# A change to a kernel

A Trainium2 kernel in raw Bass. Each change is traced through the code before it is run; then its result is given, and at the end why.

## The inputs

From the reference program:

~~~python
D_MODEL = 1024
BATCH = 1
SEQ = 2048
DEPTH = 1
HEAD_DIM = 64
N_HEADS_A = 8
N_HEADS_B = 8
WIDTH_A = N_HEADS_A * HEAD_DIM
WIDTH_B = N_HEADS_B * HEAD_DIM
MIX_WIDTH = WIDTH_A + WIDTH_B
IN_SIZES = (WIDTH_A, WIDTH_A, WIDTH_A, WIDTH_B, WIDTH_B, WIDTH_B, MIX_WIDTH)
IN_COLS = sum(IN_SIZES)
DILATED_CONFIGS = ((128, 1), (512, 4), (2048, 16))
BLK = 128
N_BUCKETS = 32
MAX_DISTANCE = 2048
LN_EPS = 1e-5
DEEPNORM_ALPHA = (2.0 * DEPTH) ** 0.25
DEEPNORM_BETA = (8.0 * DEPTH) ** -0.25
kernel_name = "hybrid_dilated_stickbreaking_deepnorm"
_drawn_inputs = setup_inputs
def setup_inputs(seed: int = 0) -> dict:
    key = jax.random.key(seed)
    ks = jax.random.split(key, 10)
    x = jax.random.normal(ks[0], (BATCH, SEQ, D_MODEL), jnp.float32)
    ln0_g = 1.0 + 0.02 * jax.random.normal(ks[1], (D_MODEL,), jnp.float32)
    ln0_b = 0.02 * jax.random.normal(ks[2], (D_MODEL,), jnp.float32)
    col_scale = np.ones((IN_COLS,), np.float32)
    offs = np.concatenate([[0], np.cumsum(IN_SIZES)])
    col_scale[offs[2]:offs[3]] = DEEPNORM_BETA
    col_scale[offs[5]:offs[6]] = DEEPNORM_BETA
    w_in = (jax.random.normal(ks[3], (DEPTH, D_MODEL, IN_COLS), jnp.float32)
            * (D_MODEL ** -0.5) * jnp.asarray(col_scale))
    w_out = (jax.random.normal(ks[4], (DEPTH, MIX_WIDTH, D_MODEL), jnp.float32)
             * (MIX_WIDTH ** -0.5) * DEEPNORM_BETA)
    b_out = 0.02 * jax.random.normal(ks[5], (DEPTH, D_MODEL), jnp.float32)
    ln_g = 1.0 + 0.02 * jax.random.normal(ks[6], (DEPTH, D_MODEL), jnp.float32)
    ln_b = 0.02 * jax.random.normal(ks[7], (DEPTH, D_MODEL), jnp.float32)
    rel_bias = 0.5 * jax.random.normal(ks[8], (N_BUCKETS, N_HEADS_A), jnp.float32)
    return {"x": x, "ln0_g": ln0_g, "ln0_b": ln0_b, "w_in": w_in, "w_out": w_out,
            "b_out": b_out, "ln_g": ln_g, "ln_b": ln_b, "rel_bias": rel_bias}
def setup_inputs(seed=0):
    import zlib
    import numpy as np
    out = dict(_drawn_inputs(seed))
    spreads = {}
    factors = {'ln0_b': 2.73, 'b_out': 3.228, 'ln_g': 2.74, 'ln_b': 2.868, 'rel_bias': 8.0}
    for name, (base, spread) in spreads.items():
        noise = np.random.default_rng([zlib.crc32(name.encode()), seed]).standard_normal(out[name].shape)
        drawn = base * np.exp(spread * noise) if base else spread * noise
        out[name] = __import__('jax').numpy.asarray(drawn.astype(out[name].dtype))
    for name, factor in factors.items():
        out[name] = (out[name] * factor).astype(out[name].dtype)
    return out
~~~

## The kernel

This version passes the check below. Parts that the changes do not touch are left out, as marked.

~~~python
from contextlib import ExitStack
import numpy as np
import concourse.bass as bass
from concourse import mybir
F32 = mybir.dt.float32
F32R = mybir.dt.float32r
ALU = mybir.AluOpType
ACT = mybir.ActivationFunctionType
T = 2048
D = 1024
DH = 64
HEADS = 8
WIDTH = HEADS * DH
IN_COLS = 6 * WIDTH + 2 * WIDTH
GATE_COL = 6 * WIDTH
P = 128
KD = D // P
TB = T // P
CH = 512
NCH = T // CH
QB = CH // P
# ... lines 22 to 25 left out
TOE = 3 * P
# ... lines 27 to 67 left out
class Memory:
    def __init__(self, nc, stack):
        self.nc, self.stack = nc, stack
        self.semaphores = []
    def sb(self, name, shape, dtype=F32):
        return self.stack.enter_context(self.nc.sbuf_tensor(name, shape, dtype))
    def ps(self, name, shape=(P, CH)):
        return self.stack.enter_context(self.nc.psum_tensor(name, list(shape), F32))
    def ring(self, name, n, shape, dtype=F32):
        return [self.sb(f"{name}{i}", shape, dtype) for i in range(n)]
    def banks(self, name, n):
        return [self.ps(f"{name}{i}") for i in range(n)]
    def sems(self, name, n):
        return [self.sem(f"{name}{i}") for i in range(n)]
    def sem(self, name):
        self.semaphores.append(self.stack.enter_context(self.nc.semaphore(name)))
        return self.semaphores[-1]
SEGMENTS = (("qk", 3 * WIDTH, 2 * WIDTH, 8), ("vb", 5 * WIDTH, 0, 4), ("va", 2 * WIDTH, 0, 4),
            ("gate", GATE_COL + WIDTH, WIDTH, 4), ("qk", 0, 0, 8), ("gate", GATE_COL, 0, 4))
# ... lines 87 to 93 stand in the diff
    X_SLOTS, W_SLOTS, ST_SLOTS, ACC_SLOTS, T_SLOTS, V_SLOTS = 8, 3, 2, 4, 2, 2
    GROUPS = [(t, ch) for ch in range(NCH) for t in range(LEAD)]
    GROUPS += [(t, ch) for t in range(LEAD, W_TILES) for ch in range(NCH)]
# ... lines 97 to 102 stand in the diff
        if kind in ("vb", "va"):
            V_INDEX[n] = len(V_INDEX)
    V_GROUPS = list(V_INDEX)
    STORES = {"qk": 2, "gate": 1, "vb": 1, "va": 6}
    VB_FIRST = next(n for n, kind in enumerate(KIND) if kind == "vb")
    VB_LAST = max(n for n, kind in enumerate(KIND) if kind == "vb")
    def stored_by(n):
        return 16 * sum(STORES[KIND[i]] for i in range(n % ST_SLOTS, n + 1, ST_SLOTS))
    def of_kind(n, kinds):
        return sum(k in kinds for k in KIND[:n + 1])
    with ExitStack() as stack:
        m = Memory(nc, stack)
# ... lines 115 to 123 left out
        st = m.ring("st", ST_SLOTS, [P, 2 * CH])
        vt = m.ring("vt", 2, [P, CH + 2])
        tin = m.ring("tin", 2, [P, CH])
        vend = m.sb("vend", [P, 4, 2, TB])
        vend_t = m.sb("vend_t", [2 * TB, CH])
# ... lines 129 to 132 left out
        x_loaded = m.sems("x_loaded", X_SLOTS)
        col_loaded, toe_loaded = m.sem("col_loaded"), m.sem("toe_loaded")
        ident_step, rb_set = m.sem("ident_step"), m.sem("rb_set")
        stats_done, mv_done, var_done, rstd_done = (m.sem("stats_done"), m.sem("mv_done"), m.sem("var_done"),
                                                    m.sem("rstd_done"))
        xh_done, tp_done = m.sem("xh_done"), m.sem("tp_done")
        full_done, hi_done, lo_done = m.sem("h_full_done"), m.sem("h_hi_done"), m.sem("h_lo_done")
        toe_mm, toe_out, toe_stored = m.sem("toe_mm"), m.sem("toe_out"), m.sem("toe_stored")
        toe_sent, toe_spread = m.sem("toe_sent"), m.sem("toe_spread")
        toe_row_d = nc.dram_tensor("toe_row_d", [3, HEADS, TOE], F32)
        w_first_loaded = m.sems("w_first_loaded", LEAD)
        wa_loaded, wa_stored = m.sems("wa_raw_loaded", A_SLOTS), m.sems("wa_stored", A_SLOTS)
        wa_hi_done, wa_split, h_stored = m.sem("wa_hi_done"), m.sem("wa_split"), m.sem("h_stored")
        w_loaded, w_hi_done, w_split = m.sem("w_loaded"), m.sem("w_hi_done"), m.sem("w_split")
        proj_done = m.sem("proj_done")
        first_done, second_done = m.sem("first_done"), m.sem("second_done")
        vt_done, tin_done, vtp_done = m.sem("vt_done"), m.sem("tin_done"), m.sem("vtp_done")
        vend_hi, vend_done, vend_tp, vend_copied = (m.sem("vend_hi"), m.sem("vend_done"), m.sem("vend_tp"),
# ... lines 151 to 157 stand in the diff
            return x_sb[2 * (a % A_SLOTS) + part][:].rearrange("p (k c) -> p k c", k=KD)
        def raw_of(t):
# ... lines 160 to 165 stand in the diff
                if n >= X_SLOTS:
                    sp.wait_ge(tp_done, KD * ((n - X_SLOTS) // QB + 1))
                sp.dma_start(x_sb[n % X_SLOTS][:], x[n * P:(n + 1) * P, :]) \
                    .then_inc(x_loaded[n % X_SLOTS], 16)
            def load_w(t):
                if t >= LEAD:
                    sp.wait_ge(w_split, t)
                done = w_first_loaded[t] if t < LEAD else w_loaded
                sp.dma_start(raw_of(t), w_tiles[t]).then_inc(done, 16)
            def load_wa(a):
                if a == 0:
                    sp.wait_ge(toe_stored, 16 * 12)
                if a >= A_SLOTS:
                    sp.wait_ge(wa_stored[a % A_SLOTS], 32 * (a // A_SLOTS))
                sp.dma_start(wa_slot(a, 0), w_tiles[W_TILES + a]).then_inc(wa_loaded[a % A_SLOTS], 16)
            def store_wa(a):
                sp.wait_ge(wa_split, a + 1)
                for part in range(2):
                    sp.dma_start(wa_d[a, part], wa_slot(a, 1 - part)).then_inc(wa_stored[a % A_SLOTS], 16)
            def store_h(i):
# ... lines 186 to 213 stand in the diff
                load_w(t)
            load_x(4)
            load_x(5)
            sp.wait_ge(w_split, 2)
            load_x(6)
            sp.wait_ge(w_split, 3)
            load_x(7)
            load_w(LEAD)
            for g in range(1, NCH):
                if g + 1 < NCH:
# ... lines 224 to 233 stand in the diff
                    sp.dma_start(rb[0:N_BUCKETS, :], rel_bias).then_inc(toe_loaded, 16)
                    sp.wait_ge(tp_done, STEPS)
                    for c in range(3):
                        sp.dma_start(x_sb[c][0:N_BUCKETS + 1, 0:TOE], onehot[:, c * TOE:(c + 1) * TOE]) \
                            .then_inc(toe_loaded, 16)
# ... lines 239 to 245 stand in the diff
                    if n == place - 4:
                        load_wa(a)
                    if n == place + 1:
                        store_wa(a)
                if n == VB_LAST + 3:
                    sp.wait_ge(vend_copied, 1)
                    for a in range(2):
# ... lines 253 to 265 stand in the diff
            pool.wait_ge(rb_set, 1)
            pool.memset(rb[:], MASKED).then_inc(rb_set, 1)
            pool.memset(ident[:], 0.0).then_inc(ident_step, 1)
            pool.wait_ge(ident_step, 1)
            pool.affine_select(out=ident[:], in_=ident[:], compare_op=ALU.not_equal, fill=1.0,
                               base=0, pattern=[[-1, P]], channel_multiplier=1) \
                .then_inc(ident_step, 1)
            for n in range(TB):
                pool.wait_ge(mv_done, n + 1)
                pool.tensor_scalar(rstd[:, n:n + 1], mv[:, n, 1:2], EPS, None, ALU.add) \
# ... lines 276 to 279 left out
            pool.wait_ge(toe_out, 3)
            for c in range(3):
                pool.dma_start(toe_row_d[c], x_sb[3 + c][0:HEADS, 0:TOE]).then_inc(toe_sent, 16)
            pool.wait_ge(toe_sent, 16 * 3)
            PAIRED = [(c, h) for c in range(3) for h in range(0, HEADS, 2)]
            for first_of in range(0, len(PAIRED), X_SLOTS):
                some = PAIRED[first_of:first_of + X_SLOTS]
                for i, (c, h) in enumerate(some):
                    pool.dma_start(x_sb[i][:, 0:2 * TOE], toe_row_d[c, h:h + 2, :].rearrange("h u -> (h u)")
                                   .partition_broadcast(P)).then_inc(toe_spread, 16)
                pool.wait_ge(toe_spread, 16 * (first_of + len(some)))
                for i, (c, h) in enumerate(some):
                    pool.dma_start(toe_d[c, h:h + 2, :, :].rearrange("h p u -> p h u"),
                                   x_sb[i][:, 0:2 * TOE].rearrange("p (h u) -> p h u", h=2)).then_inc(toe_stored, 16)
                pool.wait_ge(toe_stored, 16 * (first_of + len(some)))
        @block.tensor
        def _(pe):
# ... lines 297 to 313 left out
            def wait_acc(n):
# ... lines 315 to 318 left out
                else:
                    pe.wait_ge(second_done, n + 1)
            def transpose_values(n):
                v = V_INDEX[n]
                pe.wait_ge(tin_done, v + 1)
                if v == 0:
                    pe.wait_ge(toe_out, 3)
                if v >= V_SLOTS:
                    pe.wait_ge(second_done, V_GROUPS[v - V_SLOTS] + 1)
# ... lines 328 to 334 left out
            for s in range(STEPS):
                g, k = divmod(s, KD)
                pe.wait_ge(lo_done, s + 1)
                for t in range(LEAD):
                    n = LEAD * g + t
                    if k == 0:
                        if g == 0:
                            pe.wait_ge(w_split, t + 1)
# ... lines 343 to 347 left out
            for n in range(MAIN, len(GROUPS)):
                t, ch = GROUPS[n]
                if ch == 0:
                    pe.wait_ge(w_split, t + 1)
# ... lines 352 to 354 left out
                if n == MAIN + 3:
                    pe.wait_ge(toe_loaded, 16 * 4)
                    for c in range(3):
                        pe.matmul(toe_ps[c][0:HEADS, 0:TOE], rb[:], x_sb[c][0:N_BUCKETS + 1, 0:TOE],
                                  start=True, stop=True).then_inc(toe_mm, 1)
# ... lines 360 to 368 left out
        def _(act):
            with nc.allow_non_contiguous_dma("two short vectors"):
                act.dma_start(g_col[:], ln_g.rearrange("(k p) -> p k", p=P)).then_inc(col_loaded, 16)
                act.dma_start(b_col[:], ln_b.rearrange("(k p) -> p k", p=P)).then_inc(col_loaded, 16)
            def high_w(t):
# ... lines 374 to 377 left out
                if t >= W_SLOTS:
                    act.wait_ge(proj_done, max(n for n, (u, _) in enumerate(GROUPS) if u == t - W_SLOTS) + 1)
                act.activation(w_hi[w_slot(t)][:], raw_of(t), ACT.Copy).then_inc(w_hi_done, 1)
            def normed(s):
# ... lines 382 to 386 left out
                act.activation(h_hi[g][:, k, :], tp[s % T_SLOTS][:], ACT.Copy).then_inc(hi_done, 1)
            def first(n):
                kind = KIND[n]
                if n >= ST_SLOTS:
                    act.wait_ge(st_stored[n % ST_SLOTS], stored_by(n - ST_SLOTS))
                if kind in ("vb", "va"):
                    v = V_INDEX[n]
                    act.wait_ge(vtp_done, v + 1)
                    dst = st[n % ST_SLOTS][:].bitcast(F32R).rearrange("p (q x) -> p q x", x=2 * DH)
                    src = vtp[v % V_SLOTS][:].rearrange("p (q d) -> p q d", d=DH)
                    act.activation(dst[:, :, 0:DH], src, ACT.Copy).then_inc(first_done, 1)
                    return
                act.wait_ge(proj_done, n + 1)
                hi = st[n % ST_SLOTS][:, 0:CH]
                if kind == "qk":
                    act.activation(hi.bitcast(F32R), acc[n % ACC_SLOTS][:], ACT.Copy).then_inc(first_done, 1)
# ... lines 403 to 426 left out
            for n in range(MAIN, len(GROUPS)):
# ... lines 428 to 436 left out
                if n == MAIN + 3:
                    act.wait_ge(toe_mm, 3)
                    for c in range(3):
                        act.activation(x_sb[3 + c][0:HEADS, 0:TOE], toe_ps[c][0:HEADS, 0:TOE], ACT.Copy,
                                       scale=1.0 / SCALE).then_inc(toe_out, 1)
                if n in A_AT:
                    a = A_AT.index(n)
                    act.wait_ge(wa_loaded[a % A_SLOTS], 16 * (a // A_SLOTS + 1))
                    act.activation(wa_slot(a, 1).bitcast(F32R), wa_slot(a, 0), ACT.Copy).then_inc(wa_hi_done, 1)
                if n == VB_LAST + 2:
                    act.wait_ge(vend_tp, 1)
                    act.activation(vend_t[:], tp[0][0:2 * TB, :], ACT.Copy).then_inc(vend_copied, 1)
        @block.vector
        def _(dve):
            def moments(n):
# ... lines 452 to 457 left out
                dve.bn_aggr(mv[:, n, :], stats[n % 2][:]).then_inc(mv_done, 1)
            def normalise(n):
                dve.wait_ge(rstd_done, n + 1)
                dve.tensor_scalar(x_sb[n % X_SLOTS][:], x_sb[n % X_SLOTS][:], mv[:, n, 0:1],
                                  rstd[:, n:n + 1], ALU.subtract, ALU.mult).then_inc(xh_done, 1)
            def low_w(t):
                dve.wait_ge(w_hi_done, t + 1)
                dve.tensor_tensor(w_lo[w_slot(t)][:], raw_of(t), w_hi[w_slot(t)][:].bitcast(F32),
                                  ALU.subtract).then_inc(w_split, 1)
# ... lines 467 to 471 left out
            def second(n):
                kind = KIND[n]
                dve.wait_ge(first_done, n + 1)
                if kind in ("vb", "va"):
                    v = V_INDEX[n]
                    dst = st[n % ST_SLOTS][:].rearrange("p (q x) -> p q x", x=2 * DH)
                    src = vtp[v % V_SLOTS][:].rearrange("p (q d) -> p q d", d=DH)
                    dve.tensor_tensor(dst[:, :, DH:2 * DH].bitcast(F32R), src, dst[:, :, 0:DH],
                                      ALU.subtract).then_inc(second_done, 1)
                    return
                hi, lo = st[n % ST_SLOTS][:, 0:CH], st[n % ST_SLOTS][:, CH:2 * CH]
# ... lines 483 to 486 left out
                last.then_inc(second_done, 1)
# ... lines 488 to 535 left out
            for n in range(MAIN, len(GROUPS)):
                t, ch = GROUPS[n]
                if ch == 2 and t + 1 < W_TILES:
# ... lines 539 to 543 left out
                if n not in V_INDEX:
                    second(n)
                if n in A_AT:
                    a = A_AT.index(n)
# ... lines 548 to 554 stand in the diff
    def __init__(self, nc, stack, h_hi, h_lo):
        m = Memory(nc, stack)
        hi, lo = h_hi[:].rearrange("p k c -> p (k c)"), h_lo[:].rearrange("p k c -> p (k c)")
        self.k_both, self.q_hi2, self.q_lo0 = [hi[:, 0:T]], [hi[:, T:2 * T]], [lo[:, 0:T]]
        self.bias = [lo[:, T + 6 * P * i:T + 6 * P * (i + 1)].bitcast(F32).rearrange("p (c u) -> p c u", c=3)
                     for i in range(2)]
        self.qk_loaded, self.bias_loaded = m.sems("a_qk_loaded", 2), m.sems("bias_loaded", 2)
        self.first_loaded, self.zeros_set = m.sem("a_first_loaded"), m.sem("a_q_zeros_set")
    def add_others(self, nc, stack):
        m = Memory(nc, stack)
        for tiles, name in ((self.k_both, "k_both"), (self.q_hi2, "q_hi2"), (self.q_lo0, "q_lo0")):
# ... lines 566 to 571 left out
    def order(self, pool, c, par, done):
# ... lines 573 to 575 left out
        for dst, src in pairs:
            last = pool.tensor_copy(dst.rearrange("p (r m) -> p r m", r=DILATIONS[c]),
                                    src.bitcast(F32).rearrange("p (m r) -> p r m", r=DILATIONS[c]))
        last.then_inc(done, 1)
    def load_qk(self, sp, qk_hi_d, qk_lo_d, head, par, loaded, cols=slice(0, T)):
        q, k = head * DH, head * DH + WIDTH
        for tile, half, src, row in ((self.k_both, 0, qk_hi_d, k), (self.k_both, DH, qk_lo_d, k),
                                     (self.q_hi2, 0, qk_hi_d, q), (self.q_hi2, DH, qk_hi_d, q),
                                     (self.q_lo0, 0, qk_lo_d, q)):
            sp.dma_start(tile[par][half:half + DH, cols].bitcast(F32), src[bass.ds(row, DH), cols]) \
                .then_inc(loaded, 16)
    def load_bias(self, sp, toe_d, head, par):
        for c in range(3):
# ... lines 589 to 595 stand in the diff
    STEPS = len(UNITS) * QB
    GROUPS = HEADS * NCH
    LAST = [QB * n + QB - 1 for n, (h, g, c) in enumerate(UNITS) if c == 0]
    TRANSPOSE_LAG, HIGH_LAG, LOW_LAG, VALUES_LAG = 8, 8, 8, 11
    W_SLOTS, W_IN, Z_SLOTS, T_SLOTS, PART_SLOTS, Q_SLOTS = 12, 4, 2, 2, 4, 3
    Q_ROW, K_ROW = 2 * WIDTH, 3 * WIDTH
    A_GROUPS = A_TILES * NCH
    A_STEPS = A_GROUPS * KD * 3
    FIRST = KD * 3
# ... lines 605 to 611 left out
    def deal():
# ... lines 613 to 621 left out
        done, out = 0.227 * FIRST, []
        for v, t in zip(vector, tensor):
            done += max(high * v - t, 0.0)
            out.append(min(A_STEPS, int(done / 0.227 + 0.5)))
# ... lines 626 to 629 left out
    FIRST_FREE = next(n for n in range(GROUPS) if LAST[n] > A_END[A_TILES * (NCH - 1) - 1])
    def a_group(a):
        kind, row, _ = TILES[W_TILES + a % A_TILES]
        return kind, row, a // A_TILES
    A_STORES = [2 if a_group(a)[0] == "qk" else 1 for a in range(A_GROUPS)]
    def a_stored_by(a):
# ... lines 636 to 654 stand in the diff
        zeros = m.sb("zeros", [P, CH])
        ones_above = m.sb("ones_above", [P, CH])
        z_ps, t_ps, o_ps = m.banks("z_ps", Z_SLOTS), m.banks("wt_ps", T_SLOTS), m.banks("o_ps", 2)
        acc = m.banks("proj_a", 2)
        k_loaded = [m.sems(f"kb{par}_loaded", NCH) for par in range(2)]
        dv_loaded = [m.sems(f"dv{par}_loaded", NCH) for par in range(2)]
        q_loaded, gate_loaded = m.sems("qb_loaded", Q_SLOTS), m.sems("b_gate_loaded", 2)
        v_end_loaded = m.sems("v_end_loaded", 2)
        sel_loaded, mask_loaded, sel_done = m.sem("sel_loaded"), m.sem("mask_loaded"), m.sem("sel_done")
        zeros_set, q_zeros_set = m.sem("b_zeros_set"), m.sem("b_q_zeros_set")
        wa_loaded, h_loaded = m.sems("wa_loaded", 2), m.sems("h_loaded", 2)
        a_done, a_first, a_second = m.sem("a_done"), m.sem("a_first"), m.sem("a_second")
        z_done, w_done, scan_done = m.sem("z_done"), m.sem("w_done"), m.sem("scan_done")
# ... lines 668 to 674 stand in the diff
                if h >= 2:
                    sp.wait_ge(z_done, QB_STEPS * (h - 1))
                cols = slice(c * CH, (c + 1) * CH)
                row = K_ROW + h * DH
                sp.dma_start(k_both[h % 2][0:DH, cols].bitcast(F32), qk_hi_d[row:row + DH, cols]) \
                    .then_inc(k_loaded[h % 2][c], 16)
                sp.dma_start(k_both[h % 2][DH:P, cols].bitcast(F32), qk_lo_d[row:row + DH, cols]) \
                    .then_inc(k_loaded[h % 2][c], 16)
            def load_q(n):
                if n >= Q_SLOTS:
                    sp.wait_ge(z_done, LAST[n - Q_SLOTS] + 1)
                h, g = divmod(n, NCH)
                row, cols = Q_ROW + h * DH, slice(g * CH, (g + 1) * CH)
                for dst, src in ((q_hi2[n % Q_SLOTS][0:DH, :], qk_hi_d), (q_hi2[n % Q_SLOTS][DH:P, :], qk_hi_d),
                                 (q_lo0[n % Q_SLOTS][0:DH, :], qk_lo_d)):
                    sp.dma_start(dst.bitcast(F32), src[row:row + DH, cols]).then_inc(q_loaded[n % Q_SLOTS], 16)
# ... lines 691 to 708 left out
            def store_y(n):
                h, g = divmod(n, NCH)
                sp.wait_ge(y_done, n + 1)
                sp.dma_start(y_d[WIDTH + h * DH:WIDTH + (h + 1) * DH, g * CH:(g + 1) * CH], y_sum[n % 2][:]) \
                    .then_inc(y_stored[n % 2], 16)
            def load_wa(a):
                if a >= 2:
                    sp.wait_ge(a_done, a - 1)
                for part, tile in enumerate((wa_hi, wa_lo)):
                    sp.dma_start(tile[a % 2][:].bitcast(F32), wa_d[a % A_TILES, part]).then_inc(wa_loaded[a % 2], 16)
            def load_h(ch, piece):
                sp.wait_ge(a_done, A_TILES * (ch - 1))
# ... lines 721 to 723 left out
                sp.dma_start(tile[:, ks, :].bitcast(F32), h_d[ch - 2, part, :, ks, :]).then_inc(h_loaded[ch % 2], 16)
            def store_a(a):
                kind, row, ch = a_group(a)
                cols = slice(ch * CH, (ch + 1) * CH)
                sp.wait_ge(a_second, a + 1)
                hi, lo = st[a % 2][:, 0:CH], st[a % 2][:, CH:2 * CH]
                if kind == "qk":
                    sp.dma_start(qk_hi_d[row:row + P, cols], hi).then_inc(a_stored[a % 2], 16)
                    sp.dma_start(qk_lo_d[row:row + P, cols], lo).then_inc(a_stored[a % 2], 16)
                else:
                    sp.dma_start(gate_d[row:row + P, cols], lo).then_inc(a_stored[a % 2], 16)
            def load_first(upto):
                cols = slice(0, T - CH) if upto < NCH else slice(T - CH, T)
                stored = A_TILES * (upto - 1) + 4
                sp.wait_ge(a_done, A_TILES * (NCH - 1))
                sp.wait_ge(a_stored[stored % 2], a_stored_by(stored))
# ... lines 740 to 760 left out
            for n in range(GROUPS):
                if n + Q_SLOTS < GROUPS:
                    plan(LAST[n] + 1, load_q, n + Q_SLOTS)
                plan(LAST[n] + VALUES_LAG + 4, store_y, n)
                if n + 2 < GROUPS:
# ... lines 766 to 769 left out
                plan(A_END[a] + 3, store_a, a)
            for ch in (2, 3):
                for piece in range(2 * H_PIECES):
                    plan(A_END[A_TILES * (ch - 1) - 1] + 2 + 2 * piece, load_h, ch, piece)
# ... lines 774 to 782 stand in the diff
            load_k(0, 1)
            load_q(1)
            load_v_end(0)
            load_dv(0, 0)
            load_gate(0)
            load_gate(1)
            for s in range(STEPS + VALUES_LAG + 8):
                for what, args in later.get(s, ()):
# ... lines 791 to 798 stand in the diff
                if n == FIRST_FREE:
                    pool.wait_ge(a_done, A_TILES * (NCH - 1))
                    heads.set_zeros(pool, heads.q_lo0[0])
# ... lines 802 to 807 stand in the diff
                (h, g, c), i = UNITS[n // QB], n % QB
                group = h * NCH + g
                if c == g and i == 0:
                    pe.wait_ge(k_loaded[h % 2][g], 32 * (h // 2 + 1))
                    pe.wait_ge(q_loaded[group % Q_SLOTS], 48 * (group // Q_SLOTS + 1))
# ... lines 813 to 815 left out
                q, k = slice(i * P, (i + 1) * P), slice(c * CH, c * CH + width)
                z = z_ps[n % Z_SLOTS][:, 0:width]
                pe.matmul(z, q_hi2[group % Q_SLOTS][:, q], k_both[h % 2][:, k], start=True, stop=False)
# ... lines 819 to 830 left out
            def values(n):
# ... lines 832 to 843 left out
                cols = slice(first_block(n) * P, CH)
# ... lines 845 to 849 left out
            def project(steps):
                for step in steps:
                    a, rest = divmod(step, KD * 3)
                    k, part = divmod(rest, 3)
                    ch = a // A_TILES
                    if rest == 0:
                        pe.wait_ge(wa_loaded[a % 2], 32 * (a // 2 + 1))
                        if ch >= 2 and a % A_TILES == 0:
# ... lines 858 to 860 left out
                    wt, ht = ((wa_hi, h_hi), (wa_hi, h_lo), (wa_lo, h_hi))[part]
                    last = pe.matmul(acc[a % 2][:], wt[a % 2][:, k, :], ht[ch % 2][:, k, :],
                                     start=rest == 0, stop=rest == KD * 3 - 1)
                    if rest == KD * 3 - 1:
# ... lines 865 to 870 stand in the diff
                    scores(s)
                if 0 <= s - TRANSPOSE_LAG < STEPS:
                    transpose_block(s - TRANSPOSE_LAG)
# ... lines 874 to 876 left out
        @block.scalar
        def _(act):
# ... lines 879 to 885 left out
            def high_part(n):
                cols = slice(first_block(n) * P, CH)
# ... lines 888 to 897 left out
            def first(a):
                act.wait_ge(a_done, a + 1)
                if a >= 2:
                    act.wait_ge(a_stored[a % 2], a_stored_by(a - 2))
                hi = st[a % 2][:, 0:CH]
                if a_group(a)[0] == "qk":
# ... lines 904 to 909 stand in the diff
                if s < STEPS:
                    survive(s)
                for a in range(A_GROUPS):
# ... lines 913 to 916 left out
        @block.vector
        def _(dve):
# ... lines 919 to 933 left out
            def low_part(n):
                cols = slice(first_block(n) * P, CH)
# ... lines 936 to 938 left out
                dve.tensor_tensor(WT_lo[n % PART_SLOTS][:, cols], t_ps[n % T_SLOTS][:, cols],
                                  WT_hi[n % PART_SLOTS][:, cols].bitcast(F32), ALU.subtract).then_inc(lo_done, 1)
            def add_halves(group):
                dve.wait_ge(low_copied, group + 1)
                if group >= 2:
                    dve.wait_ge(y_stored[group % 2], 16 * (group // 2))
                dve.tensor_tensor(y_sum[group % 2][:], o_ps[group % 2][0:DH, :], o_low[group % 2][:],
                                  ALU.add).then_inc(sum_done, 1)
            def second(a):
                dve.wait_ge(a_first, a + 1)
                hi, lo = st[a % 2][:, 0:CH], st[a % 2][:, CH:2 * CH]
                if a_group(a)[0] == "qk":
                    dve.tensor_tensor(lo.bitcast(F32R), acc[a % 2][:], hi, ALU.subtract).then_inc(a_second, 1)
                else:
                    dve.tensor_tensor(lo, acc[a % 2][:], hi, ALU.mult).then_inc(a_second, 1)
# ... lines 954 to 969 left out
def dilated_phase(nc, heads, a_stored, all_stored, b_stored, all_y_stored, qk_hi_d, qk_lo_d, gate_d, va_d, toe_d, ident, y_d):
# ... lines 971 to 999 left out
    NEG_SLOTS, SCORE_SLOTS, PART_SLOTS = 2, 4, 4
    BANKS_AFTER = [[bank for bank in range(OBANKS)
                    if bank in [bank_of(t[0], t[1]) for t in bunch if t[1] % 4 == 3]] for bunch, _ in BUNCHES]
    with ExitStack() as stack:
        m = Memory(nc, stack)
        heads.add_others(nc, stack)
        k_both, q_hi2, q_lo0, bias = heads.k_both, heads.q_hi2, heads.q_lo0, heads.bias
# ... lines 1007 to 1021 left out
        gate = m.sb("gate_a", [P, T])
# ... lines 1023 to 1026 left out
        v_loaded = m.sems("va_loaded", 3)
# ... lines 1028 to 1040 left out
        y_stored = m.sem("a_y_stored")
# ... lines 1042 to 1044 left out
        block = stack.enter_context(nc.Block())
# ... lines 1046 to 1054 left out
        def _(sp):
            def load_values(head, c):
                src = va_d[c][bass.ds(head, 1), :, :, :] if c < 2 else va_d[c][bass.ds(head, 1), :, :]
                src = src.rearrange(("o p n x -> (o p) (n x)", "o (p r) n x -> (o p) (r n x)", "o (p r) x -> (o p) (r x)")[c],
# ... lines 1059 to 1207 left out
        def _(act):
# ... lines 1209 to 1224 left out
            def copy_low(it, par, bank, b):
# ... lines 1226 to 1228 left out
                src = o_ps[n % 2][:].rearrange("p (i a d) -> p i a d", i=4, a=2)
# ... lines 1230 to 1250 left out
        def _(dve):
# ... lines 1252 to 1276 left out
            def add_halves(it, par, bank, b):
                n = par * OBANKS + bank
                dve.wait_ge(low_copied, 2 + at(it, 2 * OBANKS, n + 1))
                src = o_ps[n % 2][:].rearrange("p (i a d) -> p i a d", i=4, a=2)
# ... lines 1281 to 1307 left out
            def apply_gate(pair, ch):
# ... lines 1309 to 1311 left out
                cols = gate[:, ch * CH:(ch + 1) * CH]
                dve.tensor_tensor(cols, y_ps[ch % 2][:], cols, ALU.mult).then_inc(gated, 1)
            def merge_last(ch):
# ... lines 1315 to 1319 left out
                for c in range(3):
                    src = rows[1][:, 0, tiles, 0:DH] if c == 0 else moved[:, c - 1, tiles, 0:DH]
# ... lines 1322 to 1357 left out
        def _(pool):
            def merge(it, par):
# ... lines 1360 to 1364 left out
                for c in range(3):
                    src = rows[par][:, 0, :, 0:DH] if c == 0 else moved[:, c - 1, :, 0:DH]
# ... lines 1367 to 1403 left out
def output_phase(nc, x, mv_all, rstd_all, y_d, w_out, ln0_g, ln0_b, b_out, ln_g, ln_b, out):
# ... lines 1405 to 1407 left out
    with ExitStack() as stack:
# ... lines 1409 to 1422 left out
        mv = m.ring("mv4_", 2, [P, 2])
        rstd = m.ring("rstd4_", 2, [P, 1])
# ... lines 1425 to 1438 left out
        block = stack.enter_context(nc.Block())
        @block.sync
        def _(sp):
# ... lines 1442 to 1454 left out
            def store(n):
                sp.wait_ge(res_done, n + 1)
                sp.dma_start(out[n * P:(n + 1) * P, :], res[n % 2][:]).then_inc(stored[n % 2], 16)
# ... lines 1458 to 1479 left out
            for i in range(2):
                sp.wait_ge(stored[i], 16 * TB // 2)
        @block.gpsimd
        def _(pool):
            pool.memset(neg_half[:], -0.5).then_inc(neg_half_set, 1)
            pool.wait_ge(neg_half_set, 1)
            for n in range(TB):
                pool.wait_ge(mv_done, n + 1)
                pool.tensor_scalar(rstd[n % 2][:], mv[n % 2][:, 1:2], EPS, None, ALU.add).then_inc(var_done, 1)
                pool.wait_ge(var_done, n + 1)
                pool.tensor_tensor(rstd[n % 2][:], rstd[n % 2][:], neg_half[:], ALU.pow).then_inc(rstd_done, 1)
        @block.tensor
        def _(pe):
            def products(n, k):
                for half in range(HALVES):
                    if k == 0 and n >= SLOTS:
                        pe.wait_ge(sum_done, HALVES * (n - SLOTS) + half + 1)
                    cols = slice(half * CH, (half + 1) * CH)
# ... lines 1498 to 1513 left out
        def _(act):
# ... lines 1515 to 1531 left out
            for row in (g_res, b_res):
                act.activation(row[:], row[:], ACT.Copy, scale=ALPHA).then_inc(rows_scaled, 1)
# ... lines 1534 to 1536 left out
        def _(dve):
# ... lines 1538 to 1553 left out
            def add_base(n):
                dve.wait_ge(base_done, n + 1)
                for half in range(HALVES):
                    cols = slice(half * CH, (half + 1) * CH)
                    dve.wait_ge(mm_done, HALVES * n + half + 1)
                    dve.tensor_tensor(u[n % 2][:, cols], acc[(n % SLOTS) * HALVES + half][:],
                                      base[n % SLOTS][:, cols], ALU.add).then_inc(sum_done, 1)
# ... lines 1561 to 1566 left out
                dve.bn_aggr(mv[n % 2][:], stats[n % 2][:]).then_inc(mv_done, 1)
# ... lines 1568 to 1599 left out
def build(nc, x, ln0_g, ln0_b, w_tiles, w_out, b_out, ln_g, ln_b, rel_bias, onehot, selector, mask, out):
    toe_d = nc.dram_tensor("toe_d", [3, HEADS, P, TOE], F32)
    qk_hi_d = nc.dram_tensor("qk_hi_d", [4 * WIDTH, T], F32)
    qk_lo_d = nc.dram_tensor("qk_lo_d", [4 * WIDTH, T], F32)
    gate_d = nc.dram_tensor("gate_d", [2 * WIDTH, T], F32)
    va_d = [nc.dram_tensor("va1_d", [HEADS, P, TB, 2 * DH], F32), nc.dram_tensor("va4_d", [HEADS, CH, NCH, 2 * DH], F32),
            nc.dram_tensor("va16_d", [HEADS, T, 2 * DH], F32)]
    dv_d = nc.dram_tensor("dv_d", [T, HEADS, 2 * DH], F32)
    vend_d = nc.dram_tensor("vend_d", [TB, HEADS, 2, DH], F32)
    y_d = nc.dram_tensor("y_d", [2 * WIDTH, T], F32)
    wa_d = nc.dram_tensor("wa_d", [A_TILES, 2, P, KD, P], F32)
    h_d = nc.dram_tensor("h_d", [2, 2, P, KD, CH], F32)
    with ExitStack() as stack:
        ident = stack.enter_context(nc.sbuf_tensor("ident", [P, P], F32))
        mv = stack.enter_context(nc.sbuf_tensor("mv", [P, TB, 2], F32))
        rstd = stack.enter_context(nc.sbuf_tensor("rstd", [P, TB], F32))
        with ExitStack() as held:
            h_hi = [held.enter_context(nc.sbuf_tensor("h_hi0", [P, KD, CH], F32R))]
            h_lo = [held.enter_context(nc.sbuf_tensor("h_lo0", [P, KD, CH], F32R))]
# ... lines 1619 to 1633 stand in the diff
        output_phase(nc, x, mv, rstd, y_d, w_out, ln0_g, ln0_b, b_out, ln_g, ln_b, out)
def lay_out(x, w_in):
    w = np.asarray(w_in)[0]
    cols = [w[:, c:c + tiles * P] for _, c, _, tiles in SEGMENTS]
    w = np.concatenate(cols, axis=1).reshape(KD, P, len(TILES), P)
    return np.ascontiguousarray(np.asarray(x)[0]), np.ascontiguousarray(w.transpose(2, 1, 0, 3))
def kernel(x, ln0_g, ln0_b, w_in, w_out, b_out, ln_g, ln_b, rel_bias):
    from concourse import bacc
    from concourse.bass_utils import run_bass_kernel_spmd
    x2, w_tiles = lay_out(x, w_in)
# ... lines 1644 to 1659 left out
~~~

## The check

Each version is built for the chip and then run in the instruction-level simulator with its race detector on. The run must end, and the outputs must be finite and agree with the reference within bounds. A version can fail by a data race, a semaphore race, a deadlock, NaN or inf, wrong values, a read of memory that it has not written, or a refusal by the build. The simulator fills memory that was never written with NaN and refuses most reads of bytes that still belong to an earlier tile.

## Change 1, to the kernel above

~~~diff
--- before.py
+++ after.py
@@ -87,7 +87,7 @@
 TILES = [(kind, row + P * j, j) for kind, _, row, tiles in SEGMENTS for j in range(tiles)]
 W_TILES = 20
 A_TILES = len(TILES) - W_TILES
-def front_phase(nc, x, w_tiles, ln_g, ln_b, rel_bias, onehot, toe_d, qk_hi_d, qk_lo_d, gate_d, va_d, dv_d,
+def front_phase(nc, block, x, w_tiles, ln_g, ln_b, rel_bias, onehot, toe_d, qk_hi_d, qk_lo_d, gate_d, va_d, dv_d,
                 vend_d, wa_d, h_d, ident, mv, rstd, h_hi, h_lo):
     LEAD = 3
     STEPS = NCH * KD
@@ -97,6 +97,7 @@
     MAIN = LEAD * NCH
     A_AT, A_SLOTS = (36, 38, 40, 42, 44, 46, 66, 68, 70, 72, 74, 76), 4
     H_FIRST = 26
+    LEFT = 2
     KIND = [TILES[t][0] for t, _ in GROUPS]
     V_INDEX = {}
     for n, kind in enumerate(KIND):
@@ -151,7 +152,6 @@
                                                     m.sem("vend_copied"))
         vend_stored = m.sem("vend_stored")
         st_stored = m.sems("st_stored", ST_SLOTS)
-        block = stack.enter_context(nc.Block())
         def w_slot(t):
             return t % W_SLOTS
         def wa_slot(a, part):
@@ -160,6 +160,37 @@
             if 0 < t < LEAD:
                 return x_sb[X_SLOTS - LEAD + t][:].rearrange("p (k c) -> p k c", k=KD)
             return w_raw[:]
+        def store(sp, n):
+            t, ch = GROUPS[n]
+            kind, row, j = TILES[t]
+            cols = slice(ch * CH, (ch + 1) * CH)
+            sp.wait_ge(second_done, n + 1)
+            done = st_stored[n % ST_SLOTS]
+            hi, lo = st[n % ST_SLOTS][:, 0:CH], st[n % ST_SLOTS][:, CH:2 * CH]
+            if kind == "qk":
+                sp.dma_start(qk_hi_d[row:row + P, cols], hi).then_inc(done, 16)
+                sp.dma_start(qk_lo_d[row:row + P, cols], lo).then_inc(done, 16)
+            elif kind == "gate":
+                sp.dma_start(gate_d[row:row + P, cols], lo).then_inc(done, 16)
+            elif kind == "vb":
+                sp.dma_start(dv_d[cols, 2 * j:2 * j + 2, :].rearrange("(b p) h x -> p b (h x)", p=P),
+                             st[n % ST_SLOTS][:].rearrange("p (b y) -> p b y", b=QB)).then_inc(done, 16)
+            else:
+                src = st[n % ST_SLOTS][:].rearrange("p (b h x) -> p b h x", b=QB, h=2)
+                for hh in range(2):
+                    for dst in (va_d[0][2 * j + hh, :, ch * QB:(ch + 1) * QB, :],
+                                va_d[1][2 * j + hh, :, ch, :].rearrange("(b p) x -> p b x", p=P),
+                                va_d[2][2 * j + hh, cols, :].rearrange("(b p) x -> p b x", p=P)):
+                        sp.dma_start(dst, src[:, :, hh, :]).then_inc(done, 16)
+        def close(sp):
+            for n in range(len(GROUPS) - LEFT, len(GROUPS)):
+                store(sp, n)
+            for slot in range(ST_SLOTS):
+                sp.wait_ge(st_stored[slot], stored_by(len(GROUPS) - ST_SLOTS + slot))
+            sp.wait_ge(vend_stored, 16 * 2)
+            sp.wait_ge(h_stored, 16 * 4)
+            for slot in range(A_SLOTS):
+                sp.wait_ge(wa_stored[slot], 32 * A_TILES // A_SLOTS)
         @block.sync
         def _(sp):
             def load_x(n):
@@ -186,28 +217,6 @@
                 sp.wait_ge(lo_done, STEPS)
                 for part, h in enumerate((h_hi, h_lo)):
                     sp.dma_start(h_d[i, part], h[2 + i][:].bitcast(F32)).then_inc(h_stored, 16)
-            def store(n):
-                t, ch = GROUPS[n]
-                kind, row, j = TILES[t]
-                cols = slice(ch * CH, (ch + 1) * CH)
-                sp.wait_ge(second_done, n + 1)
-                done = st_stored[n % ST_SLOTS]
-                hi, lo = st[n % ST_SLOTS][:, 0:CH], st[n % ST_SLOTS][:, CH:2 * CH]
-                if kind == "qk":
-                    sp.dma_start(qk_hi_d[row:row + P, cols], hi).then_inc(done, 16)
-                    sp.dma_start(qk_lo_d[row:row + P, cols], lo).then_inc(done, 16)
-                elif kind == "gate":
-                    sp.dma_start(gate_d[row:row + P, cols], lo).then_inc(done, 16)
-                elif kind == "vb":
-                    sp.dma_start(dv_d[cols, 2 * j:2 * j + 2, :].rearrange("(b p) h x -> p b (h x)", p=P),
-                                 st[n % ST_SLOTS][:].rearrange("p (b y) -> p b y", b=QB)).then_inc(done, 16)
-                else:
-                    src = st[n % ST_SLOTS][:].rearrange("p (b h x) -> p b h x", b=QB, h=2)
-                    for hh in range(2):
-                        for dst in (va_d[0][2 * j + hh, :, ch * QB:(ch + 1) * QB, :],
-                                    va_d[1][2 * j + hh, :, ch, :].rearrange("(b p) x -> p b x", p=P),
-                                    va_d[2][2 * j + hh, cols, :].rearrange("(b p) x -> p b x", p=P)):
-                            sp.dma_start(dst, src[:, :, hh, :]).then_inc(done, 16)
             for n in range(4):
                 load_x(n)
             for t in range(LEAD):
@@ -224,10 +233,10 @@
                     for n in range(QB * (g + 1), QB * (g + 2)):
                         load_x(n)
                 for n in range(LEAD * (g - 1), LEAD * g):
-                    store(n)
+                    store(sp, n)
             for n in range(LEAD * (NCH - 1), LEAD * NCH):
-                store(n)
-            for n in range(MAIN, len(GROUPS)):
+                store(sp, n)
+            for n in range(MAIN, len(GROUPS) - LEFT + 1):
                 t, ch = GROUPS[n]
                 if n == MAIN:
                     sp.wait_ge(rb_set, 2)
@@ -239,7 +248,7 @@
                 if ch == 1 and t + 1 < W_TILES:
                     load_w(t + 1)
                 if n > MAIN:
-                    store(n - 1)
+                    store(sp, n - 1)
                 if n in (H_FIRST, H_FIRST + 4):
                     store_h((n - H_FIRST) // 4)
                 for a, place in enumerate(A_AT):
@@ -253,13 +262,6 @@
                         sp.dma_start(vend_d[:, :, a, :],
                                      vend_t[a * TB:(a + 1) * TB, :].rearrange("b (h d) -> b h d", h=HEADS)) \
                             .then_inc(vend_stored, 16)
-            store(len(GROUPS) - 1)
-            for slot in range(ST_SLOTS):
-                sp.wait_ge(st_stored[slot], stored_by(len(GROUPS) - ST_SLOTS + slot))
-            sp.wait_ge(vend_stored, 16 * 2)
-            sp.wait_ge(h_stored, 16 * 4)
-            for slot in range(A_SLOTS):
-                sp.wait_ge(wa_stored[slot], 32 * A_TILES // A_SLOTS)
         @block.gpsimd
         def _(pool):
             pool.memset(neg_half[:], -0.5).then_inc(rb_set, 1)
@@ -548,7 +550,16 @@
                     dve.wait_ge(wa_hi_done, a + 1)
                     dve.tensor_tensor(wa_slot(a, 0).bitcast(F32R), wa_slot(a, 0), wa_slot(a, 1),
                                       ALU.subtract).then_inc(wa_split, 1)
-        return m.semaphores
+        return FrontEnd(m.semaphores, close, second_done, len(GROUPS), h_stored, vend_copied, wa_stored,
+                        32 * A_TILES // A_SLOTS, w_split, W_TILES)
+class FrontEnd:
+    def __init__(self, spent, close, second_done, groups, h_stored, vend_copied, wa_stored, wa_counts, w_split, w_tiles):
+        self.spent, self.close = spent, close
+        self.second_done, self.groups = second_done, groups
+        self.h_stored, self.h_count = h_stored, 16 * 4
+        self.vend_copied = vend_copied
+        self.wa_stored, self.wa_counts = wa_stored, wa_counts
+        self.w_split, self.w_tiles = w_split, w_tiles
 class HeadTiles:
     QK_LOADS = 5
     FIRST_LOADS = 2 * QK_LOADS
@@ -589,7 +600,7 @@
             flat = toe_d[c, bass.ds(head, 1), :, :].rearrange("o a b -> o (a b)")
             band = flat[:, P - 1:P - 1 + P * (TOE - 1)].rearrange("o (i u) -> (o i) u", u=TOE - 1)
             sp.dma_start(self.bias[par][:, c, :], band[:, 0:2 * P]).then_inc(self.bias_loaded[par], 16)
-def stick_phase(nc, spent, heads, a_stored, y_stored, h_hi, h_lo, wa_d, h_d, qk_hi_d, qk_lo_d, gate_d, dv_d, vend_d,
+def stick_phase(nc, block, front, heads, a_stored, y_stored, h_hi, h_lo, wa_d, h_d, qk_hi_d, qk_lo_d, gate_d, dv_d, vend_d,
                 toe_d, selector, mask, ident, y_d):
     QB_STEPS = NCH * (NCH + 1) // 2 * QB
     UNITS = [(h, g, c) for h in range(HEADS) for g in range(NCH) for c in range(g, -1, -1)]
@@ -636,19 +647,23 @@
         return 16 * sum(A_STORES[a % 2:a + 1:2])
     with ExitStack() as stack:
         m = Memory(nc, stack)
-        wa_hi = m.ring("wa_hi", 2, [P, KD, P], F32R)
-        wa_lo = m.ring("wa_lo", 2, [P, KD, P], F32R)
-        st = m.ring("st_a", 2, [P, 2 * CH])
-        k_both = m.ring("kb_both", 2, [P, T], F32R)
-        q_hi2 = m.ring("qb_hi2", Q_SLOTS, [P, CH], F32R)
-        q_lo0 = m.ring("qb_lo0", Q_SLOTS, [P, CH], F32R)
-        dv = m.ring("dv", 2, [P, TB, 2 * DH], F32R)
-        v_end = m.ring("v_end", 2, [QB, NCH, 2 * DH], F32R)
-        gate = m.ring("gate", 2, [DH, CH])
         w = m.ring("w", W_IN, [P, CH])
         W = m.ring("W", W_SLOTS, [P, CH])
         WT_hi = m.ring("WT_hi", PART_SLOTS, [P, CH], F32R)
         WT_lo = m.ring("WT_lo", PART_SLOTS, [P, CH], F32R)
+        dv = m.ring("dv", 2, [P, TB, 2 * DH], F32R)
+        wa_hi, wa_lo, q_hi2, q_lo0, k_both = [], [], [], [], []
+        for slot in range(2):
+            wa_hi.append(m.sb(f"wa_hi{slot}", [P, KD, P], F32R))
+            wa_lo.append(m.sb(f"wa_lo{slot}", [P, KD, P], F32R))
+        k_both.append(m.sb("kb_both0", [P, T], F32R))
+        for slot in range(Q_SLOTS):
+            q_hi2.append(m.sb(f"qb_hi2{slot}", [P, CH], F32R))
+            q_lo0.append(m.sb(f"qb_lo0{slot}", [P, CH], F32R))
+        k_both.append(m.sb("kb_both1", [P, T], F32R))
+        st = m.ring("st_a", 2, [P, 2 * CH])
+        v_end = m.ring("v_end", 2, [QB, NCH, 2 * DH], F32R)
+        gate = m.ring("gate", 2, [DH, CH])
         o_low = m.ring("o_low", 2, [DH, CH])
         y_sum = m.ring("y_sum", 2, [DH, CH])
         sel = m.sb("sel", [QB, CH], F32R)
@@ -668,7 +683,6 @@
         t_done, hi_done, lo_done = m.sem("wt_done"), m.sem("wt_hi_done"), m.sem("wt_lo_done")
         av_done, low_copied, sum_done, y_done = (m.sem("b_av_done"), m.sem("o_low_copied"),
                                                  m.sem("y_sum_done"), m.sem("b_y_done"))
-        block = stack.enter_context(nc.Block())
         @block.sync
         def _(sp):
             def load_k(h, c):
@@ -774,9 +788,13 @@
             plan(A_END[A_TILES * (NCH - 1) - 1] + 6, load_first, NCH - 1)
             plan(A_END[A_TILES * (NCH - 1) - 1] + 8, load_first_bias)
             plan(A_END[A_TILES * (NCH - 1) + 4] + 8, load_first, NCH)
+            for slot in range(3):
+                sp.wait_ge(front.wa_stored[slot], front.wa_counts)
             load_wa(0)
             load_k(0, 0)
+            sp.wait_ge(front.wa_stored[3], front.wa_counts)
             load_q(0)
+            front.close(sp)
             sp.dma_start(ones_above[:], mask).then_inc(mask_loaded, 16)
             sp.dma_start(y_sum[0][0:QB, :], selector).then_inc(sel_loaded, 16)
             load_wa(1)
@@ -791,8 +809,8 @@
                     what(*args)
         @block.gpsimd
         def _(pool):
-            for semaphore in spent:
-                pool.sem_clear(semaphore)
+            pool.wait_ge(front.wa_stored[3], front.wa_counts)
+            pool.wait_ge(front.w_split, front.w_tiles)
             for slot in range(Q_SLOTS):
                 pool.memset(q_lo0[slot][DH:P, :].bitcast(F32), 0.0).then_inc(q_zeros_set, 1)
             for n in range(GROUPS):
@@ -802,6 +820,9 @@
                 pool.wait_ge(gate_loaded[n % 2], 16 * (n // 2 + 1))
                 pool.wait_ge(sum_done, n + 1)
                 pool.tensor_tensor(y_sum[n % 2][:], y_sum[n % 2][:], gate[n % 2][:], ALU.mult).then_inc(y_done, 1)
+                if n == 1:
+                    for semaphore in front.spent:
+                        pool.sem_clear(semaphore)
         @block.tensor
         def _(pe):
             def scores(n):
@@ -865,6 +886,8 @@
                         last.then_inc(a_done, 1)
             project(range(FIRST))
             pe.wait_ge(q_zeros_set, Q_SLOTS)
+            pe.wait_ge(front.vend_copied, 1)
+            pe.wait_ge(front.second_done, front.groups)
             for s in range(STEPS + VALUES_LAG):
                 share = range(DEALT[s - 1] if s else FIRST, DEALT[s]) if s < STEPS else ()
                 if s < STEPS:
@@ -904,6 +927,7 @@
                     act.activation(hi.bitcast(F32R), acc[a % 2][:], ACT.Copy).then_inc(a_first, 1)
                 else:
                     act.activation(hi, acc[a % 2][:], ACT.Sigmoid).then_inc(a_first, 1)
+            act.wait_ge(front.h_stored, front.h_count)
             for s in range(STEPS + VALUES_LAG + 2):
                 if 0 <= s - HIGH_LAG < STEPS:
                     high_part(s - HIGH_LAG)
@@ -1619,15 +1643,16 @@
             with ExitStack() as mixing:
                 h_hi.append(mixing.enter_context(nc.sbuf_tensor("h_hi1", [P, KD, CH], F32R)))
                 h_lo.append(mixing.enter_context(nc.sbuf_tensor("h_lo1", [P, KD, CH], F32R)))
+                block = mixing.enter_context(nc.Block())
                 with ExitStack() as front:
                     front_hi = h_hi + [front.enter_context(nc.sbuf_tensor(f"h_hi{ch}", [P, KD, CH], F32R)) for ch in (2, 3)]
                     front_lo = h_lo + [front.enter_context(nc.sbuf_tensor(f"h_lo{ch}", [P, KD, CH], F32R)) for ch in (2, 3)]
-                    spent = front_phase(nc, x, w_tiles, ln0_g, ln0_b, rel_bias, onehot, toe_d, qk_hi_d, qk_lo_d, gate_d,
-                                        va_d, dv_d, vend_d, wa_d, h_d, ident, mv, rstd, front_hi, front_lo)
+                    front_end = front_phase(nc, block, x, w_tiles, ln0_g, ln0_b, rel_bias, onehot, toe_d, qk_hi_d, qk_lo_d,
+                                            gate_d, va_d, dv_d, vend_d, wa_d, h_d, ident, mv, rstd, front_hi, front_lo)
                 heads = HeadTiles(nc, held, h_hi[0], h_lo[0])
                 between = Memory(nc, held)
                 a_stored, b_stored = between.sems("a_stored", 2), between.sems("b_y_stored", 2)
-                all_stored, all_y_stored = stick_phase(nc, spent, heads, a_stored, b_stored, h_hi, h_lo, wa_d, h_d, qk_hi_d,
+                all_stored, all_y_stored = stick_phase(nc, block, front_end, heads, a_stored, b_stored, h_hi, h_lo, wa_d, h_d, qk_hi_d,
                                                        qk_lo_d, gate_d, dv_d, vend_d, toe_d, selector, mask, ident, y_d)
             dilated_phase(nc, heads, a_stored, all_stored, b_stored, all_y_stored, qk_hi_d, qk_lo_d, gate_d, va_d, toe_d,
                           ident, y_d)
~~~

### Trace

1. Hunks in order.
- `front_phase` takes `block`; `LEFT = 2` is added; its own `nc.Block()` goes.
- `store` moves out of the sync function, and a new `close(sp)` holds the last stores and the final waits.
- The front SP loop ends one trip earlier.
- `FrontEnd` carries `second_done`, `h_stored`, `vend_copied`, `wa_stored`, `w_split` and `spent`.
- `stick_phase` reorders its SBUF tensors and loses its own block.
- SP gains waits on `wa_stored[0..3]` and the `close` call; Pool gains two waits and clears `spent` after group 1; PE waits on `vend_copied` and `second_done`; ACT waits on `h_stored`.
- `build` opens one block in `mixing` around both phases.

2. What is removed: the boundary between two blocks. The stick tensors reuse front bytes, so each first write now needs its own order. The Trainium skill's overview says that engines run independently and meet only through semaphores. Whether one block accepts two functions per engine is not printed; no fault is inferred from it.

3. Group counts. `GROUPS` has 3·4 + 17·4 = 80 entries and `MAIN` is 12. The loop `range(MAIN, len(GROUPS) - LEFT + 1)` runs 12..78; `store(sp, n - 1)` covers up to 77, and `close` stores 78 and 79. Does the lost trip n = 79 drop other work? The last `place` is 76, so its `store_wa` is at 77; `VB_LAST` is 12 + 8·4 + 3 = 47, so the vend stores come at 50; `store_h` comes at 26 and 30. Nothing is dropped.

4. Constants. `wa_stored[slot]` gets two DMAs of 16 for each of three tiles: 96, and 32·12//4 = 96. `h_stored` gets four DMAs: 64, equal to `h_count`. `w_split` gets one per tile, 20. `second_done` reaches 80.

5. SBUF, relative to the end of `h_lo1`. The front has h_hi2, h_hi3, h_lo2, h_lo3 at 0–64 KiB, then tensors whose declarations are left out. From their uses: eight x slots of 4 KiB, `w_raw` 4 KiB, three `w_hi` and three `w_lo` of 4 KiB. The stick has w 0–8, W 8–32, WT_hi 32–40, WT_lo 40–48, dv 48–64, wa tiles 64–80, kb_both0 80–88, q slots 88–100, kb_both1 100–108, st_a 108–116, v_end to 120, gate to 124, o_low to 128, y_sum to 132, sel to 134, zeros to 136, ones_above to 138.

6. Range 0–64. The last readers are the `store_h` DMAs and PE. ACT has `act.wait_ge(front.h_stored, front.h_count)` before its stick loop. Its w writes follow stick scores, issued by PE after all front matmuls, and the Trainium skill's tensor-engine page says that matmuls start and complete in program order. DVE's W and WT writes hang on that chain. dv is loaded after `close`, which waited for `h_stored` and, through `store(79)`, for `second_done` 80. Ordered.

7. Range 64–100, with the x slots first (the declaration is unseen, but the waits match this layout). wa slot a uses x pair 2(a%4). `load_wa(0)` writes x0, x1 and `load_k(0, 0)` x4, x5, after `wa_stored[0..2]` reach 96. `load_q(0)` writes x6 after `wa_stored[3]`. Each store waits on `wa_split`, so the DVE and ACT accesses are older. Pool's memsets hit x6, x7 and `w_raw`; it waits for `wa_stored[3]` and `w_split` 20, and the last `low_w` follows `w_hi_done` 20, so both readers of `w_raw` are finished.

8. Range 100–124. kb_both1 is loaded by SP after `close`. st_a is written by ACT after `a_done`, which a PE matmul behind the front's matmuls raises. v_end and gate loads stand after `close`.

9. Does an ungated write, such as the initial fill of zeros (its lines are left out), hit `st`, still being stored for groups 78 and 79? Front total: 704 bytes of ident, mv, rstd, plus 131072 of h, 61440 of x and weights, 8192 st, 4112 vt, 4096 tin, 512 vend, 2048 vend_t = 212176. About 212,800 bytes are usable, leaving about 600 bytes for unseen small tensors. So st ends by about 132.6 KiB if those precede it, and zeros starts at 134, on vt. vt serves value groups, and DVE's `second(79)` stands behind `proj_done` 80. That write is therefore clear of the DMA. o_low needs values, hence dv after `close`; y_sum[0] and sel come after `close` as well.

10. PSUM. Stick banks in order: z 0–1, wt 2–3, o 4–5, proj_a 6–7. `project(range(FIRST))` writes proj_a 0 before the two new PE waits. Could it hit a front bank still being read? The front order is left out. With `acc` and `tp` in the first six, bank 6 is a vtp bank; the last value group is far before 79, and PE's `wait_acc` lets late groups begin only after earlier `second_done` counts, so its readers are done. `vend_copied` and `second_done` 80 guard the other six banks before `scores(0)`.

11. DRAM reads moved ahead of `close`. `load_wa(0)` reads wa_d[0], covered by `wa_stored[0]`. `load_k(0, 0)` reads rows from 1536, stored by tile 4 in group 16. Is that store known complete? `first(18)` waits `st_stored[0]` for group 16, `second(18)` follows it, and SP's `store(18)` waits `second_done` 19. So SP is behind the landed data. `load_q(0)` reads group 0, covered the same way. All other reads come after `close`, including h_d.

12. Clears. Pool clears after `gate_loaded[1]` and `sum_done` 2. SP issued `load_gate(1)` after every wait in `close`. DVE raised `sum_done` behind all its front waits; ACT's low copies and PE's products precede it, with their front waits earlier in their queues. Final increments such as `vend_stored`, `wa_stored` and `second_done` were waited on. The clear already stood beside live stick semaphores before, merely earlier; it is later now and still inside the shared block.

13. Is there a cycle? SP before `close` needs only front work already issued at trip 77; PE needs `second_done` 80, which needs no store of 78 or 79; Pool needs SP stores and DVE; ACT needs `h_stored` from trip 30. No engine waits on stick work to finish the front.

14. Weighing. No fault follows from the printed lines. The riskiest access is Pool's memset of `q_lo0` over x6, x7 and `w_raw`, closed by `pool.wait_ge(front.w_split, front.w_tiles)` and the `wa_stored[3]` wait; the unseen SBUF and PSUM order is the remaining doubt. The forecast is a pass.

Verdict before the run: it passes the check (chance of passing: 80 in 100).

### Result

The version failed with a semaphore race.

~~~text
SemaphoreRace: Pool (I-14234) drains, which waits for semaphore $124  to reach 48, the software DGE's count for the DMAs it queued on it, but the semaphore is at 0 after being decremented or cleared without a dma_reset: on hardware Pool is still waiting (dma_reset the semaphore before clearing it).
~~~

## Trying a fix

Pool reached a drain that still wanted semaphore $124 at 48, the count of software DGE DMAs queued on it, and found 0 after a clear with no `dma_reset`. The count fits `toe_sent`: three `pool.dma_start(toe_row_d[c], ...)` of 16. Change 1 removed the block end between the phases and placed `pool.sem_clear(semaphore)` after group 1, so the clear now precedes the shared block's closing drain, likely I-14234. Step 12 checked waits and increments, but not that drain. `toe_spread` and `toe_stored`, 12 DMAs and 192 each, have the same slip. Without a `dma_reset`, or a Pool drain that meets the counts before the clear, all three must keep their counts until the shared block's closing drain and be cleared before any later phase that uses their numbers. A small Pool block after `mixing` restores the old order of drain, then clear; the other semaphores can stay where they are.

~~~diff
--- before.py
+++ after.py
@@ -551,6 +551,10 @@
                     dve.tensor_tensor(wa_slot(a, 0).bitcast(F32R), wa_slot(a, 0), wa_slot(a, 1),
                                       ALU.subtract).then_inc(wa_split, 1)
-        return FrontEnd(m.semaphores, close, second_done, len(GROUPS), h_stored, vend_copied, wa_stored,
-                        32 * A_TILES // A_SLOTS, w_split, W_TILES)
+        queued = (toe_sent, toe_spread, toe_stored)
+        spent = [s for s in m.semaphores if all(s is not q for q in queued)]
+        front_end = FrontEnd(spent, close, second_done, len(GROUPS), h_stored, vend_copied, wa_stored,
+                             32 * A_TILES // A_SLOTS, w_split, W_TILES)
+        front_end.queued = queued
+        return front_end
 class FrontEnd:
     def __init__(self, spent, close, second_done, groups, h_stored, vend_copied, wa_stored, wa_counts, w_split, w_tiles):
@@ -1655,4 +1659,9 @@
                 all_stored, all_y_stored = stick_phase(nc, block, front_end, heads, a_stored, b_stored, h_hi, h_lo, wa_d, h_d, qk_hi_d,
                                                        qk_lo_d, gate_d, dv_d, vend_d, toe_d, selector, mask, ident, y_d)
+            with nc.Block() as sweep:
+                @sweep.gpsimd
+                def _(pool):
+                    for semaphore in front_end.queued:
+                        pool.sem_clear(semaphore)
             dilated_phase(nc, heads, a_stored, all_stored, b_stored, all_y_stored, qk_hi_d, qk_lo_d, gate_d, va_d, toe_d,
                           ident, y_d)
~~~

The shared block's drain finds 48, 192 and 192 on the three toe semaphores, and they are cleared only afterwards, as across the old block boundary, which passed. No SBUF or PSUM is added. The risks are that a block with only a Pool function does not order the other engines before the dilated phase, that semaphore numbers are reused earlier than assumed, and that the first stop hid a later race. The old order makes a pass likely. Chance of passing: 77 in 100.

The patched version passed the check.

The run confirms that keeping the three toe semaphores out of the clear inside the shared block is enough; the patched version was not run on a chip. The message names one semaphore at 48; that the other two had to be kept out as well follows from its rule and was not tried apart. The patch cures the fault and keeps the merged front and stick block. It adds one more block end before the dilated phase. That the three "must" be cleared there rests on a guess at how left-out code reuses semaphore numbers; no run tested it. No other printed clear has this slip.

## Why change 1 failed

The deciding rule comes from the message: a Pool drain such as this one waits for the software DGE's count for the DMAs it queued on a semaphore, so a clear before the drain that is to meet the count, without a `dma_reset`, leaves Pool waiting. On hardware that is a hang; chip behaviour was not run.

Before the change the front had its own block and the same clears stood in the next one. Likely the drain that closed the front's block had met these counts before they were cleared.

The trace in hindsight. Step 12 went wrong. It checked that the increments were waited on, then closed with "The clear already stood beside live stick semaphores before, merely earlier; it is later now and still inside the shared block." That compares places in the program without asking what stood between the Pool DMAs and the clear. Step 2 saw the lost boundary but treated it only as ordering between engines over bytes. Step 13 searched for cycles without counting the drain. Step 14 repeats the gap: it leaves only the unseen SBUF and PSUM order in doubt, not the cleared semaphores.

The printed code showed the pieces, though not the drain's rule: three semaphores incremented by `pool.dma_start`, all made with `m.sem`, all in `front.spent`, cleared before the shared block ends. The patched version takes just these three out of that clear.

One address in step 7 is also off, harmlessly: under its own layout `load_k(0, 0)` writes only `cols` of one `CH`, 2 KiB within x4, and does not reach x5. The byte totals of steps 5 and 9 recount correctly.

To carry over. Before semaphores are cleared, check whether any of them counts Pool-issued DMAs. By the checker's message, if no Pool drain has met that count before the clear, the next Pool drain still expects it in full unless a dma_reset precedes the clear. Both passing versions clear these semaphores only after a block that held their DMAs has ended, and merging two blocks can take away the block end that stood before the clear.
